# Reordering the last expert pair: weight stream order, PE, ACT and DVE schedules, and PSUM banks for its combine

A Trainium2 kernel in raw Bass, reviewed for correctness before it was run.

## The reference

~~~python
import jax, jax.numpy as jnp
from jax import lax
import numpy as np
D_MODEL = 1024
BATCH = 1
SEQ = 256
DEPTH = 1
DEC_BATCH = 8
DEC_SEQ = 8
PAST_LEN = 1024
PAGE_SIZE = 128
SWA_HEADS = 8
SWA_KV_HEADS = 2
SWA_HEAD_DIM = 64
SWA_GROUP = SWA_HEADS // SWA_KV_HEADS
WINDOW = 128
SWA_BLOCK = 128
ATTN_SCALE = SWA_HEAD_DIM ** -0.5
GLA_HEADS = 4
GLA_DK = 64
GLA_DV = 128
GLA_GATE_RANK = 16
GLA_GATE_NORM = 16.0
GLA_CHUNK = 16
GLA_SCALE = GLA_DK ** -0.5
A_WIDTH = SWA_HEADS * SWA_HEAD_DIM
KV_WIDTH = SWA_KV_HEADS * SWA_HEAD_DIM
GLA_K_WIDTH = GLA_HEADS * GLA_DK
B_WIDTH = GLA_HEADS * GLA_DV
IN_SPLITS = (A_WIDTH, KV_WIDTH, KV_WIDTH, GLA_K_WIDTH, GLA_K_WIDTH, B_WIDTH, GLA_GATE_RANK, B_WIDTH, D_MODEL, D_MODEL)
IN_WIDTH = sum(IN_SPLITS)
N_EXPERTS = 32
TOP_K = 4
D_FF = D_MODEL
SWIGLU_ALPHA = 1.702
SWIGLU_LIMIT = 7.0
MOE_BLOCK = 128
NORM_EPS = 1e-5
QK_EPS = 1e-6
NEG_INF = -1e30
kernel_name = "hybrid_swa_sink_gla_moe_step"
def rmsnorm(x, g, eps):
    xf = x.astype(jnp.float32)
    y = xf * lax.rsqrt(jnp.mean(xf * xf, axis=-1, keepdims=True) + eps)
    return (y * g.astype(jnp.float32)).astype(x.dtype)
def mixer_inputs(x, norm1, w_in, q_norm, k_norm, w_gk, b_gk):
    lead = x.shape[:-1]
    u = rmsnorm(x, norm1, NORM_EPS) @ w_in
    offsets = np.cumsum(IN_SPLITS)[:-1].tolist()
    qa, ka, va, qb, kb, vb, g_low, r_b, g_a, g_b = jnp.split(u, offsets, axis=-1)
    qa = rmsnorm(qa.reshape(*lead, SWA_HEADS, SWA_HEAD_DIM), q_norm, QK_EPS)
    ka = rmsnorm(ka.reshape(*lead, SWA_KV_HEADS, SWA_HEAD_DIM), k_norm, QK_EPS)
    va = va.reshape(*lead, SWA_KV_HEADS, SWA_HEAD_DIM)
    qb = qb.reshape(*lead, GLA_HEADS, GLA_DK) * GLA_SCALE
    kb = kb.reshape(*lead, GLA_HEADS, GLA_DK)
    vb = vb.reshape(*lead, GLA_HEADS, GLA_DV)
    log_a = (jax.nn.log_sigmoid((g_low @ w_gk + b_gk).astype(jnp.float32)) / GLA_GATE_NORM).reshape(*lead, GLA_HEADS, GLA_DK)
    return qa, ka, va, qb, kb, vb, log_a, r_b, g_a, g_b
def attend_with_sinks(s, v, sinks, eq):
    sink = sinks.astype(jnp.float32).reshape(SWA_KV_HEADS, SWA_GROUP, 1, 1)
    sink = jnp.broadcast_to(sink, s.shape[:-1] + (1,))
    p = jax.nn.softmax(jnp.concatenate([s, sink], axis=-1), axis=-1)[..., :-1]
    return jnp.einsum(eq, p.astype(v.dtype), v)
def swa_prompt(q, k, v, sinks):
    bsz, L = q.shape[:2]
    nb = L // SWA_BLOCK
    qb = q.reshape(bsz, nb, SWA_BLOCK, SWA_KV_HEADS, SWA_GROUP, SWA_HEAD_DIM)
    def band(t):
        tb = t.reshape(bsz, nb, SWA_BLOCK, SWA_KV_HEADS, SWA_HEAD_DIM)
        prev = jnp.pad(tb, ((0, 0), (1, 0), (0, 0), (0, 0), (0, 0)))[:, :-1]
        return jnp.concatenate([prev, tb], axis=2)
    kb, vb = band(k), band(v)
    s = jnp.einsum('bnqkgd,bnckd->bnkgqc', qb, kb, preferred_element_type=jnp.float32) * ATTN_SCALE
    qi = jnp.arange(SWA_BLOCK)[:, None]
    ci = jnp.arange(2 * SWA_BLOCK)[None, :]
    dist = SWA_BLOCK + qi - ci
    band_mask = (dist >= 0) & (dist < WINDOW)
    key_pos = jnp.arange(nb)[:, None, None] * SWA_BLOCK + ci[None] - SWA_BLOCK
    mask = band_mask[None] & (key_pos >= 0)
    s = jnp.where(mask[None, :, None, None], s, NEG_INF)
    o = attend_with_sinks(s, vb, sinks, 'bnkgqc,bnckd->bnqkgd')
    return o.reshape(bsz, L, A_WIDTH)
def swa_sample(q, k, v, cache_k, cache_v, sinks):
    bsz, L = q.shape[:2]
    w = cache_k.shape[1]
    keys = jnp.concatenate([cache_k.astype(k.dtype), k], axis=1)
    vals = jnp.concatenate([cache_v.astype(v.dtype), v], axis=1)
    qg = q.reshape(bsz, L, SWA_KV_HEADS, SWA_GROUP, SWA_HEAD_DIM)
    s = jnp.einsum('bqkgd,bckd->bkgqc', qg, keys, preferred_element_type=jnp.float32) * ATTN_SCALE
    dist = w + jnp.arange(L)[:, None] - jnp.arange(w + L)[None, :]
    mask = (dist >= 0) & (dist < WINDOW)
    s = jnp.where(mask, s, NEG_INF)
    o = attend_with_sinks(s, vals, sinks, 'bkgqc,bckd->bqkgd').reshape(bsz, L, A_WIDTH)
    return o, keys[:, -w:], vals[:, -w:]
def gla_chunked(q, k, v, log_a, s0):
    out_dtype = v.dtype
    bsz, L, nh, dk = q.shape
    dv = v.shape[-1]
    c = GLA_CHUNK if L % GLA_CHUNK == 0 else L
    n = L // c
    def chunks(t):
        t = t.astype(jnp.float32)
        return jnp.moveaxis(t.reshape(bsz, n, c, *t.shape[2:]), 1, 0)
    causal = jnp.tril(jnp.ones((c, c), dtype=bool))[None, :, :, None, None]
    def step(s, inp):
        qc, kc, vc, gc = inp
        b = jnp.cumsum(gc, axis=1)
        o_inter = jnp.einsum('bthk,bhkv->bthv', qc * jnp.exp(b), s)
        rel = jnp.where(causal, b[:, :, None] - b[:, None, :], -jnp.inf)
        a = jnp.einsum('bthk,btshk,bshk->bhts', qc, jnp.exp(rel), kc)
        o_intra = jnp.einsum('bhts,bshv->bthv', a, vc)
        b_last = b[:, -1]
        s_new = jnp.exp(b_last)[..., None] * s + jnp.einsum('bshk,bshv->bhkv', kc * jnp.exp(b_last[:, None] - b), vc)
        return s_new, o_inter + o_intra
    s_final, o = lax.scan(step, s0.astype(jnp.float32), (chunks(q), chunks(k), chunks(v), chunks(log_a)))
    o = jnp.moveaxis(o, 0, 1).reshape(bsz, L, nh, dv)
    return o.astype(out_dtype), s_final
def expert_mlp(x, w1, b1, w2, b2):
    u = x @ w1 + b1
    x_glu = jnp.minimum(u[..., ::2], SWIGLU_LIMIT)
    x_lin = jnp.clip(u[..., 1::2], -SWIGLU_LIMIT, SWIGLU_LIMIT)
    return (x_glu * jax.nn.sigmoid(SWIGLU_ALPHA * x_glu) * (x_lin + 1.0)) @ w2 + b2
def moe(h, w_router, b_router, w1, b1, w2, b2):
    lead = h.shape[:-1]
    x2 = h.reshape(-1, D_MODEL)
    T = x2.shape[0]
    logits = jnp.dot(x2, w_router, preferred_element_type=jnp.float32) + b_router.astype(jnp.float32)
    top_v, top_e = lax.top_k(logits, TOP_K)
    gate = jax.nn.softmax(top_v, axis=-1)
    flat_e = top_e.reshape(-1).astype(jnp.int32)
    flat_t = jnp.repeat(jnp.arange(T, dtype=jnp.int32), TOP_K)
    flat_g = gate.reshape(-1)
    order = jnp.argsort(flat_e)
    se = flat_e[order]
    counts = jnp.bincount(flat_e, length=N_EXPERTS).astype(jnp.int32)
    padded = (counts + MOE_BLOCK - 1) // MOE_BLOCK * MOE_BLOCK
    pad_end = jnp.cumsum(padded)
    pad_start = pad_end - padded
    start = jnp.cumsum(counts) - counts
    dest = pad_start[se] + jnp.arange(T * TOP_K, dtype=jnp.int32) - start[se]
    n_rows = -(-(T * TOP_K + N_EXPERTS * (MOE_BLOCK - 1)) // MOE_BLOCK) * MOE_BLOCK
    n_blocks = n_rows // MOE_BLOCK
    row_tok = jnp.full((n_rows,), T, jnp.int32).at[dest].set(flat_t[order])
    row_g = jnp.zeros((n_rows,), jnp.float32).at[dest].set(flat_g[order])
    blk_e = jnp.minimum(jnp.searchsorted(pad_end, jnp.arange(n_blocks, dtype=jnp.int32) * MOE_BLOCK, side='right'), N_EXPERTS - 1)
    x_pad = jnp.concatenate([x2, jnp.zeros((1, D_MODEL), x2.dtype)], axis=0)
    xb = x_pad[row_tok].reshape(n_blocks, MOE_BLOCK, D_MODEL)
    def expert_block(args):
        xe, e = args
        return expert_mlp(xe, w1[e], b1[e], w2[e], b2[e])
    yb = lax.map(expert_block, (xb, blk_e)).reshape(n_rows, D_MODEL)
    y = jax.ops.segment_sum(yb.astype(jnp.float32) * row_g[:, None], row_tok, num_segments=T + 1)[:T]
    return y.astype(h.dtype).reshape(*lead, D_MODEL)
def block_output(x, oa, ob, r_b, g_a, g_b, gla_norm, w_a, w_b, w_o, norm2, w_router, b_router, w1, b1, w2, b2):
    ob = rmsnorm(ob, gla_norm, NORM_EPS).reshape(*x.shape[:-1], B_WIDTH) * jax.nn.silu(r_b)
    merged = jax.nn.sigmoid(g_a) * (oa @ w_a) + jax.nn.sigmoid(g_b) * (ob @ w_b)
    h = x + merged @ w_o
    return h + moe(rmsnorm(h, norm2, NORM_EPS), w_router, b_router, w1, b1, w2, b2)
def decoder_layer(x_p, x_s, cache_k, cache_v, s_gla, norm1, w_in, q_norm, k_norm, sinks, w_gk, b_gk,
                  gla_norm, w_a, w_b, w_o, norm2, w_router, b_router, w1, b1, w2, b2):
    mix_w = (norm1, w_in, q_norm, k_norm, w_gk, b_gk)
    out_w = (gla_norm, w_a, w_b, w_o, norm2, w_router, b_router, w1, b1, w2, b2)
    qa, ka, va, qb, kb, vb, la, rb, ga, gb = mixer_inputs(x_p, *mix_w)
    oa = swa_prompt(qa, ka, va, sinks)
    s0 = jnp.zeros((x_p.shape[0], GLA_HEADS, GLA_DK, GLA_DV), jnp.float32)
    ob, s_p = gla_chunked(qb, kb, vb, la, s0)
    y_p = block_output(x_p, oa, ob, rb, ga, gb, *out_w)
    k_p, v_p = ka[:, -WINDOW:], va[:, -WINDOW:]
    qa, ka, va, qb, kb, vb, la, rb, ga, gb = mixer_inputs(x_s, *mix_w)
    oa, k_s, v_s = swa_sample(qa, ka, va, cache_k, cache_v, sinks)
    ob, s_s = gla_chunked(qb, kb, vb, la, s_gla)
    y_s = block_output(x_s, oa, ob, rb, ga, gb, *out_w)
    return y_p, y_s, (k_p, v_p, s_p, k_s, v_s, s_s)
def setup_inputs(seed: int = 0) -> dict:
    key = jax.random.key(seed)
    ks = jax.random.split(key, 32)
    def nrm(k, shape, scale):
        return jax.random.normal(k, shape, jnp.float32) * scale
    win = min(WINDOW, PAST_LEN)
    return {
        "x_prompt": nrm(ks[0], (BATCH, SEQ, D_MODEL), 1.0),
        "x_sample": nrm(ks[1], (DEC_BATCH, DEC_SEQ, D_MODEL), 1.0),
        "cache_swa_k": nrm(ks[2], (DEPTH, DEC_BATCH, win, SWA_KV_HEADS, SWA_HEAD_DIM), 1.0),
        "cache_swa_v": nrm(ks[3], (DEPTH, DEC_BATCH, win, SWA_KV_HEADS, SWA_HEAD_DIM), 1.0),
        "state_gla": nrm(ks[4], (DEPTH, DEC_BATCH, GLA_HEADS, GLA_DK, GLA_DV), 1.0),
        "norm1": 1.0 + nrm(ks[5], (DEPTH, D_MODEL), 0.01),
        "w_in": nrm(ks[6], (DEPTH, D_MODEL, IN_WIDTH), D_MODEL ** -0.5),
        "q_norm": 1.0 + nrm(ks[7], (DEPTH, SWA_HEAD_DIM), 0.01),
        "k_norm": 1.0 + nrm(ks[8], (DEPTH, SWA_HEAD_DIM), 0.01),
        "sinks": nrm(ks[9], (DEPTH, SWA_HEADS), 0.5),
        "w_gk": nrm(ks[10], (DEPTH, GLA_GATE_RANK, GLA_K_WIDTH), GLA_GATE_RANK ** -0.5),
        "b_gk": nrm(ks[11], (DEPTH, GLA_K_WIDTH), 0.01),
        "gla_norm": 1.0 + nrm(ks[12], (DEPTH, GLA_DV), 0.01),
        "w_a": nrm(ks[13], (DEPTH, A_WIDTH, D_MODEL), A_WIDTH ** -0.5),
        "w_b": nrm(ks[14], (DEPTH, B_WIDTH, D_MODEL), B_WIDTH ** -0.5),
        "w_o": nrm(ks[15], (DEPTH, D_MODEL, D_MODEL), D_MODEL ** -0.5),
        "norm2": 1.0 + nrm(ks[16], (DEPTH, D_MODEL), 0.01),
        "w_router": nrm(ks[17], (DEPTH, D_MODEL, N_EXPERTS), D_MODEL ** -0.5),
        "b_router": nrm(ks[18], (DEPTH, N_EXPERTS), 0.01),
        "w1": nrm(ks[19], (DEPTH, N_EXPERTS, D_MODEL, 2 * D_FF), D_MODEL ** -0.5),
        "b1": nrm(ks[20], (DEPTH, N_EXPERTS, 2 * D_FF), 0.01),
        "w2": nrm(ks[21], (DEPTH, N_EXPERTS, D_FF, D_MODEL), D_FF ** -0.5),
        "b2": nrm(ks[22], (DEPTH, N_EXPERTS, D_MODEL), 0.01),
    }
def reference(x_prompt, x_sample, cache_swa_k, cache_swa_v, state_gla, norm1, w_in, q_norm, k_norm, sinks,
              w_gk, b_gk, gla_norm, w_a, w_b, w_o, norm2, w_router, b_router, w1, b1, w2, b2):
    y_p, y_s = x_prompt, x_sample
    states = []
    for l in range(DEPTH):
        y_p, y_s, st = decoder_layer(
            y_p, y_s, cache_swa_k[l], cache_swa_v[l], state_gla[l],
            norm1[l], w_in[l], q_norm[l], k_norm[l], sinks[l], w_gk[l], b_gk[l],
            gla_norm[l], w_a[l], w_b[l], w_o[l], norm2[l], w_router[l], b_router[l],
            w1[l], b1[l], w2[l], b2[l])
        states.append(st)
    swa_k_prompt = jnp.stack([st[0] for st in states])
    swa_v_prompt = jnp.stack([st[1] for st in states])
    gla_state_prompt = jnp.stack([st[2] for st in states])
    swa_k_sample = jnp.stack([st[3] for st in states])
    swa_v_sample = jnp.stack([st[4] for st in states])
    gla_state_sample = jnp.stack([st[5] for st in states])
    return (y_p, y_s, swa_k_prompt, swa_v_prompt, gla_state_prompt, swa_k_sample, swa_v_sample, gla_state_sample)
_drawn_inputs = setup_inputs
def setup_inputs(seed=0):
    import zlib
    import numpy as np
    out = dict(_drawn_inputs(seed))
    spreads = {}
    factors = {'q_norm': 7.651,
     'k_norm': 5.986,
     'sinks': 35.031,
     'b_gk': 13.007,
     'b1': 8.0,
     'b2': 8.0,
     'gla_norm': 2.897}
    for name, (base, spread) in spreads.items():
        noise = np.random.default_rng([zlib.crc32(name.encode()), seed]).standard_normal(out[name].shape)
        drawn = base * np.exp(spread * noise) if base else spread * noise
        out[name] = __import__('jax').numpy.asarray(drawn.astype(out[name].dtype))
    for name, factor in factors.items():
        out[name] = (out[name] * factor).astype(out[name].dtype)
    return out
~~~

## The kernel before

This version passed the check below.

Parts that the change does not touch are left out, as marked.

~~~python
from contextlib import ExitStack
import numpy as np
import concourse.bass as bass
from concourse import mybir
F32 = mybir.dt.float32
I32 = mybir.dt.int32
U32 = mybir.dt.uint32
ALU = mybir.AluOpType
ACT = mybir.ActivationFunctionType
AX = mybir.AxisListType
P = 128
D = 1024
KD = D // P
PROMPT, NSEQ, TSEQ = 256, 8, 8
T = PROMPT + NSEQ * TSEQ
TILES = [(0, 128), (128, 128), (256, 64)]
ROUTED = (2, 0, 1)
HEADS, KVH, HD = 8, 2, 64
GROUP = HEADS // KVH
GH, GDK, GDV, RANK = 4, 64, 128, 16
PAIRS = GH // 2
CHUNK = 32
NCH = PROMPT // CHUNK
CPT = P // CHUNK
EXPERTS, TOPK, FF = 32, 4, 1024
SLOTS = 64
PASSES = T // SLOTS
KF = FF // P
NORM_EPS, QK_EPS, NEG = 1e-5, 1e-6, -1e30
SCALE = 0.125
GATE_NORM = 16.0
C_Q, C_K, C_V, C_QB, C_KB, C_VB = 0, 512, 640, 768, 1024, 1280
C_GLOW, C_RB, C_GA, C_GB = 1792, 1808, 2320, 3344
UNIT = 256
W_UNITS = [C_K, C_Q, C_Q + UNIT, C_QB, C_KB, C_VB, C_VB + UNIT] + [C_RB + UNIT * i for i in range(2)] \
    + [C_GA + UNIT * i for i in range(4)] + [C_GB + UNIT * i for i in range(4)]
NU = len(W_UNITS)
RING = 20
FIRST_SLOT, STREAM_SLOTS = 6, 6
ROOM_ORDER = [0, 12, 16, 4, 8]
ROOMS = len(ROOM_ORDER)
TILE_ORDER = [("k", 0)] + [("va", t) for t in range(3)] + [("q", j) for j in range(4)] \
    + [("qb", j) for j in range(2)] + [("kb", j) for j in range(2)] + [("glow", 0)] \
    + [("vb", t) for t in range(3)] + [("rb", j) for j in range(4)] \
    + [("ga", j) for j in range(8)] + [("gb", j) for j in range(8)]
FIRST_RB = 16
N_USES = ["n1_column", "vectors"] + [f"norm{j}" for j in range(5)] + ["keys"] + [f"attend{s}" for s in range(5)] \
    + [f"gkeys{t}" for t in range(3)] + [f"dv{h}" for h in range(GH)]
XY_USES = ["z"] + [f"scores{s}" for s in range(5)] + ["decays_p", "decays_s"] + [f"state{w}" for w in range(4)]
VW_USES = ["cache"] + [f"probs{s}" for s in range(5)] + ["gla_p", "gla_s"]
def use(uses, name):
    return uses.index(name) + 1
NORMED = [0, 4, 5, 6, 7]
def tiles_done(kind, j):
    return TILE_ORDER.index((kind, j)) + 1
def unit_done(m):
    last = [("va", 2), ("q", 3), ("q", 3), ("qb", 1), ("kb", 1), ("vb", 2), ("vb", 2)]
    return tiles_done(*last[m]) if m < len(last) else FIRST_RB + 2 * (m - 6)
CHUNKS = []
for _p in range(EXPERTS // 2):
    CHUNKS += [("w1", 2 * _p, h) for h in range(2)]
    if _p:
        CHUNKS += [("w2", 2 * _p - 1, 0)]
    CHUNKS += [("w1", 2 * _p + 1, h) for h in range(2)] + [("w2", 2 * _p, 0)]
CHUNKS += [("w2", EXPERTS - 1, 0)]
CHUNK_AT = {c: i for i, c in enumerate(CHUNKS)}
def halved(i):
    return i <= 3 * ROOMS or i >= len(CHUNKS) - 9
LANDED = {}
for _i in range(len(CHUNKS)):
    for _h in range(2 if halved(_i) else 1):
        if _h == 0 and _i in (0, ROOMS):
            continue
        LANDED[_i, _h] = 1 + max((n for (j, h), n in LANDED.items() if j % ROOMS == _i % ROOMS and h == _h), default=0)
CONST_AT, _at = {}, 0
for _name, _w in [("ident", 128), ("head_mean", 128), ("dv_mean", 128), ("before", 128), ("ones", 128),
                  ("band", 256), ("sample_mask", 384), ("gla_mask", 128), ("gla_smask", 64),
                  ("chunk_of", 2), ("seq_of", 4), ("head_of", 4), ("keep", 320), ("slot", 64),
                  ("expert", 32), ("twin", 128), ("before_s", 128), ("fold", 32)]:
    CONST_AT[_name] = (_at, _w)
    _at += _w
NCONST = _at
def constants():
    c = {n: np.zeros((P, w), np.float32) for n, (_, w) in CONST_AT.items()}
    p = np.arange(P)
    c["ident"][:] = np.eye(P)
    c["head_mean"][:] = (p[:, None] // HD == p[None] // HD) / HD
    c["dv_mean"][:] = 1.0 / GDV
    c["before"][:] = p[:, None] < p[None]
# ... lines 90 to 113 left out
def layer(nc: bass.Bass, x_prompt, x_sample, cache_k, cache_v, state_gla, norm1, w_in, q_norm, k_norm,
          sinks, w_gk, b_gk, gla_norm, w_a, w_b, w_o, norm2, w_router, b_router, w1, b1, w2, b2, consts,
          y_prompt, y_sample, k_prompt, v_prompt, s_prompt, k_sample, v_sample, s_sample):
    with ExitStack() as ctx:
        def sb(name, shape, dt=F32):
            return ctx.enter_context(nc.sbuf_tensor(name, shape, dt))
        def sem(name):
            return ctx.enter_context(nc.semaphore(name))
# ... lines 122 to 168 left out
        PT_ = PAIRS * T
# ... lines 170 to 222 left out
        ps = ctx.enter_context(nc.psum_tensor("ps", [P, 8, 512], F32))
        NB, XB, YB, VB_, WB = 3, 4, 5, 6, 7
# ... lines 225 to 291 left out
        def _(sp):
# ... lines 293 to 346 left out
            def load_part(n):
                at, part = early_parts[n]
                sp.dma_start(part, w1r[0, 0, 1][:, at:at + part.shape[1]]).then_inc(parts_in, 16)
            def load_ahead(k):
                _, e, h = CHUNKS[ROOMS]
# ... lines 352 to 415 left out
            HALF = EXPERTS // 2
            with sp.If(busiest > SLOTS):
                with sp.Fori(1, PASSES) as b:
# ... lines 419 to 423 left out
                    last_loads(EXPERTS * b)
                sp.wait_ge(comb_added, 3 * (HALF * PASSES + 1))
                sp.nop()
            for t in range(3):
                sp.wait_ge(half_added, t + 1)
                store_half(t, 0)
            for t in range(3):
                sp.wait_ge(comb_added, 3 * HALF + t + 1)
                store_half(t, 1)
            sp.wait_ge(stores, 16 * 20)
# ... lines 434 to 484 left out
        def _(pe):
# ... lines 486 to 660 left out
            def turn_keys(t):
# ... lines 662 to 666 left out
                mm.then_inc(n_ready, 1)
            def state_steps(which):
                take(XY_USES, xy_freed, f"state{which}")
                pe.wait_ge(n_freed, use(N_USES, f"gkeys{min(which, 2)}"))
                t = min(which, 2)
                for j in range(PAIRS):
# ... lines 673 to 761 left out
            for m in range(KD):
                branch(wb_sb, obT, m, KD + m)
            def project_h(t, c, ks, last=False):
                t0, r = TILES[t]
                for k in ks:
# ... lines 767 to 775 left out
            def turn_h(t, part=0):
# ... lines 777 to 792 left out
                mm.then_inc(hnT_psum, 1)
            def logit_parts(t, steps=(0, 1)):
                t0, r = TILES[t]
                if t == 2:
# ... lines 797 to 801 left out
                else:
                    pe.wait_ge(hnT_ready, 4 if steps[-1] else 2)
                for step in steps:
                    for a in range(4):
# ... lines 806 to 833 left out
            def pick_part(half, t, last):
                for k in range(4):
                    at = 512 * half + P * k
                    mm = pe.matmul(ps[:, XB + half, P * k:P * k + P], hn[:, t, at:at + P], pick[:, t, :],
                                   start=False, stop=last and k == 3, skip_group_check=True)
                return mm
            def pick_sample():
                for k in range(4):
                    for half in range(2):
                        rows_ = slice(64 * half, 64 * half + 64)
                        pe.matmul(ps[:, XB + half, P * k:P * k + P], hn[rows_, 2, P * k:P * k + P], pick[rows_, 2, :],
                                  start=(k == 0), stop=False, skip_group_check=True)
            def first_parts(t, halves=(0, 1)):
                pe.wait_ge(h_ready, 3)
# ... lines 848 to 888 left out
            first_parts(2)
            logit_parts(1, (1,))
            first_parts(0, (0,))
            logits(1)
            first_parts(0, (1,))
            places(1, [2, 0])
            places(1, [1])
            first_parts(1)
            def count_tokens():
                for t, (_, r) in enumerate(TILES):
                    mm = pe.matmul(ps[0:1, NB, 96:128], const("ones")[0:r, 0:1], sel[0:r, t, :],
                                   start=(t == 0), stop=(t == 2))
                mm.then_inc(pos_psum, 1)
            def turn_dense_gates():
                pe.wait_ge(route_ready, 1)
                pe.wait_ge(lgt_freed, 3)
                for t, (t0, r) in enumerate(TILES):
                    mm = pe.transpose(ps[0:EXPERTS, 6, t0:t0 + r], gates[0:r, t, 0:EXPERTS], ident[0:r, 0:r])
                mm.then_inc(gT_psum, 1)
            def gather(p, added):
                pe.wait_ge(pick_ready, p + 3)
                if added is not None:
                    pe.wait_ge(comb_added, added)
                pick_sample()
                for half in range(2):
                    pick_part(half, 0, False)
                    pick_part(half, 1, True).then_inc(gather_done, 1)
            def up(n, which, again=None, first=False):
                if not first:
                    pe.wait_ge(u_copied, n)
                fresh = again is None and n == 0
                order = (2, 3, 0, 1, 4, 5, 6, 7) if fresh else range(KD)
                for at, k in enumerate(order):
                    if first and at == 4:
                        count_tokens()
                    if which == 0 and at % 4 == 0:
                        pe.wait_ge(xe_ready, n + 1 + at // 4)
                    stationary = xeT[:, k, SLOTS * which:SLOTS * (which + 1)]
                    if again is None:
                        i = CHUNK_AT["w1", n, k // 4]
                        slot = ROOM_ORDER[i % ROOMS] + k % 4
                        if fresh and k < 2:
                            if k:
                                pe.wait_ge(parts_in, 16 * len(early_parts))
                            else:
                                pe.wait_ge(early_in, 16)
                        elif i == ROOMS and k % 4 == 0:
                            pe.wait_ge(ahead_in, 32)
                        elif k % 2 == 0 and (i, k % 4 // 2) in LANDED:
                            pe.wait_ge(chunk_in[i % ROOMS][k % 4 // 2], 16 * LANDED[i, k % 4 // 2])
                    else:
                        slot = k
                        pe.wait_ge(w1_in[k], 16 * again + 16)
                    parts = [(0, ring[:, slot, :])]
                    if fresh and k < 2:
                        parts = early_parts if k else [(0, early)]
                    for c0, part in parts:
                        columns = part.rearrange("p (j q x) -> p q j x", q=4, x=4)
                        into = slice(c0 // 4, (c0 + part.shape[1]) // 4)
                        for q in range(4):
                            o = 64 * (q % 2)
                            mm = pe.matmul(ps[o:o + 64, q // 2, into].rearrange("p (j x) -> p j x", x=4),
                                           stationary, columns[:, q], start=(at == 0), stop=(at == KD - 1),
                                           skip_group_check=fresh)
                    mm.then_inc(w1_used, 1)
            def turn(n, first=False):
                pe.wait_ge(u_copied, n + 1)
                if not first:
                    pe.wait_ge(lin_biased, n)
                elif n == 0:
                    pe.wait_ge(count_ready, 1)
# ... lines 960 to 965 left out
            def down_end(c, part, loads=None):
                main, j = loads is None, 2 * c + part
                slot = ROOM_ORDER[CHUNK_AT["w2", EXPERTS - 1, 0] % ROOMS] + j if main else j
                for f in range(4 * part, 4 * part + 4):
                    if f % 2 == 0:
                        pe.wait_ge(w2_last[4 * c + f // 2], 16 if main else 16 * loads + 16)
                    for a in range(2):
                        at = 512 * (f % 4) + 256 * a
                        mm = pe.matmul(ps[64 * a:64 * a + 64, 7 - c, 0:256], hT[:, 1, order_of(f), :],
                                       ring[:, slot, at:at + 256], start=(f == 0), stop=(f == KF - 1), skip_group_check=True)
                mm.then_inc(w2_used, 1)
            def combine_end(p, c, tiles):
                for t in tiles:
                    t0, r = TILES[t]
                    out = ps[:, (0, XB)[c] + t, :] if t < 2 else ps[64 * c:64 * c + 64, 2 + c, :]
                    pe.matmul(out, gpickT[:, t0:t0 + r], y_sb[:, 512 * c:512 * c + 512], start=True, stop=True
                              ).then_inc(comb_done if c else half_done, 1)
            def down(n, which, loads=None, first=False, last=False, steps=range(KF)):
                pe.wait_ge(h_act, n + 1)
                if not first:
                    pe.wait_ge(y_copied, n)
                for f in steps:
                    if loads is None:
                        i = CHUNK_AT["w2", n, 0]
                        slot = ROOM_ORDER[i % ROOMS] + f // 2
                        if f % 4 == 0 and (i, f // 4) in LANDED:
# ... lines 992 to 1000 left out
                    for c in range(2):
                        mm = pe.matmul(ps[64 * c:64 * c + 64, 6, :], hT[:, which, order_of(f), :],
                                       ring[:, slot, D * (f % 2) + 512 * c:D * (f % 2) + 512 * c + 512],
                                       start=(f == 0), stop=(f == KF - 1))
                    if f % 2:
                        mm.then_inc(w2_used, 1)
            def turn_gates(p):
                pe.wait_ge(gpick_ready, p + 1)
                pe.wait_ge(xe_ready, 2 * p + 2)
                for t, (t0, r) in enumerate(TILES):
                    mm = pe.transpose(ps[:, 7, t0:t0 + r], gpick[0:r, t, :], ident[0:r, 0:r])
                mm.then_inc(gpT_done, 1)
# ... lines 1013 to 1017 left out
            def add_biases(t, bank):
                if t == 1:
                    pe.wait_ge(comb_added, 1)
                else:
                    pe.wait_ge(b2_in, 16)
                t0, r = TILES[t]
                spread(bank, t, gateT[:, t0:t0 + r], b2r)
            def combine(c, t, bank):
                if bank == XB:
                    pe.wait_ge(comb_added, c)
                t0, r = TILES[t]
                spread(bank, t, gpickT[:, t0:t0 + r], [y_sb[:, 0:512], y_sb[:, 512:D]])
            def body(p, again=None, loads=None, first=False):
                main = again is None
                fresh = first and main
                if first and not main:
                    gather(p, 3 * p + 3)
                up(2 * p, 0, again, first=fresh)
                if not first:
                    down(2 * p - 1, 1, loads)
                elif main:
                    turn_dense_gates()
                turn(2 * p, first=fresh)
                if not first:
                    pe.wait_ge(y_copied, 2 * p)
                    pe.wait_ge(gpT_copied, p)
                    combine(3 * p, 0, XB)
                elif main:
                    pe.wait_ge(gT_copied, 1)
                    add_biases(0, XB)
                up(2 * p + 1, 1, None if main else again + 1)
                if not first:
                    combine(3 * p + 1, 1, XB)
                elif main:
                    add_biases(1, XB)
                pe.wait_ge(lin_biased, 2 * p + 1)
                if not first:
                    combine(3 * p + 2, 2, 2)
                elif main:
                    add_biases(2, 2)
                down(2 * p, 0, None if main else loads + 1, first=fresh)
                pe.wait_ge(comb_added, 3 * p + 3)
                turn(2 * p + 1)
                turn_gates(p)
                gather(p + 1, 3 * p + 3)
            def last_body(p, again=None, loads=None, b=None):
                main = again is None
                up(2 * p, 0, again)
                down(2 * p - 1, 1, loads)
                turn(2 * p)
                pe.wait_ge(y_copied, 2 * p)
                pe.wait_ge(gpT_copied, p)
                combine(3 * p, 0, XB)
                combine(3 * p + 1, 1, 0)
                pe.wait_ge(lin_biased, 2 * p + 1)
                combine(3 * p + 2, 2, 2)
                turn_gates(p)
                pe.wait_ge(comb_added, 3 * p + 2)
                up(2 * p + 1, 1, None if main else again + 1)
                down(2 * p, 0, None if main else loads + 1, steps=range(2))
                pe.wait_ge(comb_added, 3 * p + 3)
                turn(2 * p + 1)
                down(2 * p, 0, None if main else loads + 1, steps=range(2, KF))
                pe.wait_ge(h_act, 2 * p + 2)
                pe.wait_ge(gpT_copied, p + 1)
                pe.wait_ge(u_copied, 2 * p + 2)
                pe.wait_ge(lin_biased, 2 * p + 2)
                down_end(0, 0, b)
                down_end(0, 1, b)
                pe.wait_ge(y_copied, 2 * p + 1)
                down_end(1, 0, b)
                pe.wait_ge(y_half_copied, 1 if main else b + 1)
                combine_end(p, 0, (0, 1))
                down_end(1, 1, b)
                combine_end(p, 0, (2,))
                pe.wait_ge(y_copied, 2 * p + 2)
                combine_end(p, 1, (0, 1, 2))
            HALF = EXPERTS // 2
            for p in range(HALF - 1):
                body(p, first=p == 0)
            last_body(HALF - 1)
            pe.wait_ge(count_ready, 1)
            busiest = pe.value_load(most[0:1, 0:1], min_val=0, max_val=T)
            with pe.If(busiest > SLOTS):
                with pe.Fori(0, PASSES - 1) as b:
                    body(HALF * b + HALF, EXPERTS * b, (EXPERTS - 1) * b, first=True)
                    with pe.Fori(1, HALF - 1) as i:
                        body(HALF * b + HALF + i, EXPERTS * b + 2 * i, (EXPERTS - 1) * b + 2 * i)
# ... lines 1106 to 1109 left out
        def _(act):
            steps = [0]
            def link(ins):
                steps[0] += 1
                ins.then_inc(act_steps, 1)
                act.wait_ge(act_steps, steps[0])
            act.dma_start(norm1_row[:, :], norm1.rearrange("l (k p) -> (l k) p", p=P)).then_inc(norm1_in, 16)
            for t in (1, 2):
# ... lines 1118 to 1254 left out
            def root_h(t):
# ... lines 1256 to 1259 left out
                for half in range(2 if t < 2 else 1):
                    at = slice(512 * half, 512 * half + 512)
                    out = nc.scalar.activation(hn[:, t, at].rearrange("p (k q) -> p q k", q=P),
                                               acc[:, t, at].rearrange("p (q k) -> p q k", k=4), ACT.Copy,
                                               scale=small[:, 52 + t:53 + t])
                out.then_inc(hn_ready, 1)
# ... lines 1266 to 1293 left out
            for t in ROUTED:
                exps_top(t)
            def copy_u(n, first=False):
                act.wait_ge(w1_used, KD * n + KD)
                if not first:
                    act.wait_ge(ut_done, n)
                nc.scalar.copy(u_sb[:, :, :], ps[:, 0:2, :]).then_inc(u_copied, 1)
            def gate_sigmoid(n, first=False):
                act.wait_ge(glu_ready, n + 1)
                if not first:
                    act.wait_ge(h_act, n)
                nc.scalar.activation(sig, glu, ACT.Sigmoid, scale=1.702).then_inc(sig_ready, 1)
            def copy_y(n, which, combined):
                act.wait_ge(w2_used, 4 * n + 4)
                act.wait_ge(comb_done, combined)
                rows_ = slice(SLOTS * which, SLOTS * which + SLOTS)
                nc.scalar.copy(y_sb[rows_, 0:512], ps[0:64, 6, :])
                nc.scalar.copy(y_sb[rows_, 512:D], ps[64:128, 6, :]).then_inc(y_copied, 1)
            def copy_y_end(n, combined):
                act.wait_ge(comb_done, combined)
                for c in range(2):
                    act.wait_ge(w2_used, 4 * n + 2 * c + 2)
                    for a in range(2):
                        at = 512 * c + 256 * a
                        out = nc.scalar.copy(y_sb[64:128, at:at + 256], ps[64 * a:64 * a + 64, 7 - c, 0:256])
                    out.then_inc(y_copied if c else y_half_copied, 1)
            def copy_gates(p):
                act.wait_ge(gpT_done, p + 1)
                act.wait_ge(comb_done, 3 * p + 3)
                nc.scalar.copy(gpickT, ps[:, 7, 0:T]).then_inc(gpT_copied, 1)
            def body(p, first=False, main=False):
                copy_u(2 * p, first=first and main)
                if not first:
                    copy_y(2 * p - 1, 1, 3 * p)
                elif main:
                    act.wait_ge(gT_psum, 1)
                    nc.scalar.copy(gateT[:, :], ps[0:EXPERTS, 6, 0:T]).then_inc(gT_copied, 1)
                gate_sigmoid(2 * p, first=first and main)
                copy_u(2 * p + 1)
                copy_y(2 * p, 0, 3 * p + 3)
                copy_gates(p)
                gate_sigmoid(2 * p + 1)
            def last_body(p):
                copy_u(2 * p)
                copy_y(2 * p - 1, 1, 3 * p)
                gate_sigmoid(2 * p)
                copy_gates(p)
                copy_u(2 * p + 1)
                gate_sigmoid(2 * p + 1)
                copy_y(2 * p, 0, 3 * p + 3)
                copy_y_end(2 * p + 1, 3 * p + 3)
            HALF = EXPERTS // 2
            body(0, first=True, main=True)
            for i in range(1, HALF - 1):
                body(i)
            last_body(HALF - 1)
            act.wait_ge(count_ready, 1)
            busiest = act.value_load(most[0:1, 0:1], min_val=0, max_val=T)
            with act.If(busiest > SLOTS):
                with act.Fori(1, PASSES) as b:
                    body(HALF * b, first=True)
                    with act.Fori(1, HALF - 1) as i:
                        body(HALF * b + i)
                    last_body(HALF * b + HALF - 1)
                act.nop()
            act.nop()
        @block.vector
        def _(dve):
            steps = [0]
            def link(ins):
                steps[0] += 1
                ins.then_inc(dve_steps, 1)
                dve.wait_ge(dve_steps, steps[0])
            def wide(ap, shape):
                return ap.broadcast_to(shape)
# ... lines 1369 to 1372 left out
            def mean_x(t):
                r = TILES[t][1]
                dve.wait_ge(ss_ready, t + 1)
                link(dve.tensor_scalar(small[0:r, 4 + t:5 + t], small[0:r, t:t + 1], 1.0 / D, NORM_EPS, ALU.mult, ALU.add))
                dve.reciprocal(small[0:r, 4 + t:5 + t], small[0:r, 4 + t:5 + t]).then_inc(inv_ms_ready, 1)
            def take_row(t):
# ... lines 1379 to 1393 left out
            for j in range(5):
                b = j % 2
                dve.wait_ge(n_ready, use(N_USES, f"norm{j}"))
                if j >= 2:
                    dve.wait_ge(qk_done, j - 1)
                dve.tensor_scalar(rstd_qk[:, b, :], ps[:, NB, 0:T], QK_EPS, None, ALU.add).then_inc(n_freed, 1)
                dve.wait_ge(n_freed, use(N_USES, f"norm{j}"))
                dve.reciprocal(rstd_qk[:, b, :], rstd_qk[:, b, :]).then_inc(var_ready, 1)
# ... lines 1402 to 1417 left out
            link(dve.tensor_tensor(sink_s[:, :, :], sinkc[:, :].rearrange("p (g h) -> p g h", g=KVH),
                                   wide(const("head_of").unsqueeze(1), [P, KVH, GROUP]), ALU.mult))
            link(dve.tensor_reduce(small[:, 36:38], sink_s[:, :, :], AX.X, ALU.add))
            link(dve.tensor_copy(sinkr[:, 2, :].rearrange("p (g h) -> p g h", g=KVH),
                                 wide(small[:, 36:38].unsqueeze(2), [P, KVH, 2])))
# ... lines 1423 to 1501 left out
            def mask_keys(t):
# ... lines 1503 to 1506 left out
                else:
                    dve.tensor_tensor(kB[:, t, :, :], wide(ps[:, NB, 0:256].unsqueeze(1), [P, 2, 256]),
                                      wide(const("chunk_of").unsqueeze(2), [P, 2, 256]), ALU.mult).then_inc(n_freed, 1)
            def step_states(which):
                dve.wait_ge(xy_ready, use(XY_USES, f"state{which}"))
                if which == 2:
                    dve.wait_ge(s0_in, 16)
# ... lines 1514 to 1573 left out
            for h in range(GH):
                merge_a(h + 1)
                dve.wait_ge(n_ready, use(N_USES, f"dv{h}"))
                dve.tensor_scalar(rstd_o[:, h, :], ps[:, NB, 0:T], NORM_EPS, None, ALU.add).then_inc(n_freed, 1)
                dve.wait_ge(n_freed, use(N_USES, f"dv{h}"))
                dve.reciprocal(rstd_o[:, h, :], rstd_o[:, h, :]).then_inc(varo_ready, 1)
# ... lines 1580 to 1585 left out
            for m in range(KD):
# ... lines 1587 to 1589 left out
                dve.wait_ge(mg_freed, u + 1)
                dve.tensor_tensor(xnT[:, m, :], gaT[:, m, :], gbT[:, m, :], ALU.add).then_inc(merged_ready, 1)
            def add_h(t, a, b, nth):
                bank = (XB, VB_ + a // 512, 1)[t]
# ... lines 1594 to 1619 left out
            def choose(t):
# ... lines 1621 to 1623 left out
                dve.scalar_tensor_tensor(lg[t], ps[:, 0, 0:EXPERTS], small[:, 52 + t:53 + t], b_rt[:, :],
                                         ALU.mult, ALU.add).then_inc(lgt_freed, 1)
                dve.wait_ge(lgt_freed, nth)
                link(dve.max(top8[t], lg[t]))
# ... lines 1628 to 1634 left out
            def placed(t):
# ... lines 1636 to 1638 left out
                dve.scalar_tensor_tensor(place[:, t, 0:EXPERTS], ps[:, NB, 0:EXPERTS], 1.0, sel[:, t, :],
                                         ALU.add, ALU.mult).then_inc(placed_freed, 1)
                dve.wait_ge(placed_freed, nth)
                dve.tensor_tensor(pick[:, t, :].rearrange("p (e s) -> p e s", e=2), slots_of(2),
# ... lines 1643 to 1690 left out
            def pick_tokens(p, e):
# ... lines 1692 to 1695 left out
                last.then_inc(pick_ready, 1)
            def pick_gates(p, e, fresh=False):
                if not fresh:
                    dve.wait_ge(gpT_done, p)
                for which in range(2):
                    for t, (_, r) in enumerate(TILES):
                        last = dve.tensor_scalar(gpick[0:r, t, SLOTS * which:SLOTS * (which + 1)],
                                                 const("slot", r),
                                                 place[0:r, t, bass.ds(e + which, 1)],
                                                 gates[0:r, t, bass.ds(e + which, 1)], ALU.is_equal, ALU.mult)
                last.then_inc(gpick_ready, 1)
            def take_tokens(p, fresh=False):
                if not fresh:
                    dve.wait_ge(w1_used, 2 * KD * p)
                else:
                    dve.wait_ge(n2_in, 16)
                for half in range(2):
                    dve.wait_ge(gather_done, 2 * p + half + 1)
                    dve.tensor_tensor(xeT[:, 4 * half:4 * half + 4, :], ps[:, XB + half, :].rearrange("p (k s) -> p k s", k=4),
                                      wide(n2_cols[:, 4 * half:4 * half + 4].unsqueeze(2), [P, 4, P]), ALU.mult
                                      ).then_inc(xe_ready, 1)
            def swiglu(n, e, which, fresh=False):
                dve.wait_ge(ut_done, n + 1)
                if not fresh:
                    dve.wait_ge(h_act, n)
                dve.tensor_tensor(glu, ps[:, 2, :].rearrange("p (f t) -> p f t", f=KF),
                                  wide(b1T[:, bass.ds(e, 1), 0, :].rearrange("p a f -> p (a f)").unsqueeze(2), [P, KF, SLOTS]),
                                  ALU.add).then_inc(glu_biased, 1)
                dve.wait_ge(glu_biased, n + 1)
                dve.tensor_scalar(glu, glu, 7.0, None, ALU.min).then_inc(glu_ready, 1)
                dve.tensor_tensor(lin, ps[:, 3, :].rearrange("p (f t) -> p f t", f=KF),
                                  wide(b1T[:, bass.ds(e, 1), 1, :].rearrange("p a f -> p (a f)").unsqueeze(2), [P, KF, SLOTS]),
                                  ALU.add).then_inc(lin_biased, 1)
                dve.wait_ge(lin_biased, n + 1)
                dve.tensor_scalar(lin, lin, 7.0, -7.0, ALU.min, ALU.max).then_inc(lin_ready, 1)
                dve.wait_ge(lin_ready, n + 1)
                dve.scalar_tensor_tensor(lin, lin, 1.0, glu, ALU.add, ALU.mult).then_inc(prod_ready, 1)
                dve.wait_ge(prod_ready, n + 1)
                dve.wait_ge(sig_ready, n + 1)
                if not fresh:
                    dve.wait_ge(w2_used, 4 * (n - 1))
                dve.tensor_tensor(hT[:, which, :, :], lin, sig, ALU.mult).then_inc(h_act, 1)
            def add(c, t, bank=XB):
                dve.wait_ge(comb_done, c + 1)
                if t < 2:
                    dve.tensor_tensor(acc[:, t, :], acc[:, t, :],
                                      ps[:, bank:bank + 2, :].rearrange("p a b -> p (a b)"), ALU.add).then_inc(comb_added, 1)
                else:
                    dve.tensor_tensor(acc[:, t, 0:512], acc[:, t, 0:512], ps[:, bank, :], ALU.add).then_inc(comb_added, 1)
            def body(p, i, first=False, main=False, last=False):
                fresh = first and main
                if first:
                    take_tokens(p, fresh)
                if fresh:
                    weigh()
                    count()
                pick_gates(p, 2 * i, fresh)
                if not last:
                    pick_tokens(p + 1, 2 * i + 2)
                swiglu(2 * p, 2 * i, 0, fresh)
                if not first or main:
                    for t in range(3):
                        add(3 * p + t, t, (XB, 0 if last else XB, 2)[t])
                swiglu(2 * p + 1, 2 * i + 1, 1)
                if not last:
                    take_tokens(p + 1)
            def tail(p, c0):
                for c in range(2):
                    for t in range(3):
                        if c:
                            dve.wait_ge(comb_done, 3 * p + t + 1)
                        else:
                            dve.wait_ge(half_done, c0 + t + 1)
                        if t < 2:
                            into, bank = acc[:, t, 512 * c:512 * c + 512], ps[:, (0, XB)[c] + t, :]
                        else:
                            into, bank = acc[64 * c:64 * c + 64, 2, 0:512], ps[64 * c:64 * c + 64, 2 + c, :]
                        dve.tensor_tensor(into, into, bank, ALU.add).then_inc(comb_added if c else half_added, 1)
            HALF = EXPERTS // 2
            body(0, 0, first=True, main=True)
            for i in range(1, HALF - 1):
                body(i, i)
            body(HALF - 1, HALF - 1, last=True)
            tail(HALF, 0)
            busiest = dve.value_load(most[0:1, 0:1], min_val=0, max_val=T)
            with dve.If(busiest > SLOTS):
                with dve.Fori(1, PASSES) as b:
                    dve.tensor_scalar(const("slot"), const("slot"), float(SLOTS), None, ALU.add).then_inc(slots_moved, 1)
                    dve.wait_ge(slots_moved, b)
                    pick_tokens(HALF * b, 0)
# ... lines 1786 to 1790 left out
_INS = ["x_prompt", "x_sample", "cache_swa_k", "cache_swa_v", "state_gla", "norm1", "w_in", "q_norm", "k_norm",
        "sinks", "w_gk", "b_gk", "gla_norm", "w_a", "w_b", "w_o", "norm2", "w_router", "b_router", "w1", "b1",
        "w2", "b2"]
_OUTS = [(1, 256, 1024), (8, 8, 1024), (1, 1, 128, 2, 64), (1, 1, 128, 2, 64), (1, 1, 4, 64, 128),
         (1, 8, 128, 2, 64), (1, 8, 128, 2, 64), (1, 8, 4, 64, 128)]
def kernel(**inputs):
    import concourse.bacc as bacc
    from concourse.bass_utils import run_bass_kernel_spmd
    nc = bacc.Bacc("TRN2", target_bir_lowering=False, num_devices=1, dynamic_dma_scratch_size=4096)
    arrays, args = {}, []
    for name in _INS + ["consts"]:
        a = constants() if name == "consts" else np.ascontiguousarray(inputs[name])
        arrays[f"in_{name}"] = a
        args.append(nc.dram_tensor(f"in_{name}", a.shape, mybir.dt.from_np(a.dtype), kind="ExternalInput").ap())
    for i, shape in enumerate(_OUTS):
        args.append(nc.dram_tensor(f"out_{i}", shape, F32, kind="ExternalOutput").ap())
# ... lines 1807 to 1810 left out
~~~

## The change

The last pair of experts is rescheduled so that less serial work remains at the end of the MoE stage. The down projection of the previous expert now runs first, and its `w2` chunk moves ahead in `CHUNKS`. The first half of `up(2 * p, 0)` covers the copy of that result, and the three combines of the previous pair are issued between the two halves of `up`. The second combine moves from banks 0 and 1 to banks 6 and 7, so the open up-projection keeps banks 0 and 1, and ACT and DVE follow the new order.

~~~diff
--- before.py
+++ after.py
@@ -57,10 +57,12 @@
     last = [("va", 2), ("q", 3), ("q", 3), ("qb", 1), ("kb", 1), ("vb", 2), ("vb", 2)]
     return tiles_done(*last[m]) if m < len(last) else FIRST_RB + 2 * (m - 6)
 CHUNKS = []
 for _p in range(EXPERTS // 2):
+    if _p == EXPERTS // 2 - 1:
+        CHUNKS += [("w2", 2 * _p - 1, 0)]
     CHUNKS += [("w1", 2 * _p, h) for h in range(2)]
-    if _p:
+    if 0 < _p < EXPERTS // 2 - 1:
         CHUNKS += [("w2", 2 * _p - 1, 0)]
     CHUNKS += [("w1", 2 * _p + 1, h) for h in range(2)] + [("w2", 2 * _p, 0)]
 CHUNKS += [("w2", EXPERTS - 1, 0)]
 CHUNK_AT = {c: i for i, c in enumerate(CHUNKS)}
@@ -912,14 +914,15 @@
                 pick_sample()
                 for half in range(2):
                     pick_part(half, 0, False)
                     pick_part(half, 1, True).then_inc(gather_done, 1)
-            def up(n, which, again=None, first=False):
+            def up(n, which, again=None, first=False, steps=range(KD)):
                 if not first:
                     pe.wait_ge(u_copied, n)
                 fresh = again is None and n == 0
                 order = (2, 3, 0, 1, 4, 5, 6, 7) if fresh else range(KD)
-                for at, k in enumerate(order):
+                for at in steps:
+                    k = order[at]
                     if first and at == 4:
                         count_tokens()
                     if which == 0 and at % 4 == 0:
                         pe.wait_ge(xe_ready, n + 1 + at // 4)
@@ -1061,22 +1064,22 @@
                 turn_gates(p)
                 gather(p + 1, 3 * p + 3)
             def last_body(p, again=None, loads=None, b=None):
                 main = again is None
-                up(2 * p, 0, again)
                 down(2 * p - 1, 1, loads)
-                turn(2 * p)
+                up(2 * p, 0, again, steps=range(4))
                 pe.wait_ge(y_copied, 2 * p)
                 pe.wait_ge(gpT_copied, p)
                 combine(3 * p, 0, XB)
-                combine(3 * p + 1, 1, 0)
-                pe.wait_ge(lin_biased, 2 * p + 1)
+                combine(3 * p + 1, 1, 6)
+                pe.wait_ge(lin_biased, 2 * p)
                 combine(3 * p + 2, 2, 2)
+                up(2 * p, 0, again, steps=range(4, KD))
+                pe.wait_ge(comb_added, 3 * p + 3)
                 turn_gates(p)
-                pe.wait_ge(comb_added, 3 * p + 2)
+                turn(2 * p)
                 up(2 * p + 1, 1, None if main else again + 1)
                 down(2 * p, 0, None if main else loads + 1, steps=range(2))
-                pe.wait_ge(comb_added, 3 * p + 3)
                 turn(2 * p + 1)
                 down(2 * p, 0, None if main else loads + 1, steps=range(2, KF))
                 pe.wait_ge(h_act, 2 * p + 2)
                 pe.wait_ge(gpT_copied, p + 1)
@@ -1333,12 +1336,12 @@
                 copy_y(2 * p, 0, 3 * p + 3)
                 copy_gates(p)
                 gate_sigmoid(2 * p + 1)
             def last_body(p):
+                copy_y(2 * p - 1, 1, 3 * p)
                 copy_u(2 * p)
-                copy_y(2 * p - 1, 1, 3 * p)
+                copy_gates(p)
                 gate_sigmoid(2 * p)
-                copy_gates(p)
                 copy_u(2 * p + 1)
                 gate_sigmoid(2 * p + 1)
                 copy_y(2 * p, 0, 3 * p + 3)
                 copy_y_end(2 * p + 1, 3 * p + 3)
@@ -1751,12 +1754,15 @@
                     count()
                 pick_gates(p, 2 * i, fresh)
                 if not last:
                     pick_tokens(p + 1, 2 * i + 2)
-                swiglu(2 * p, 2 * i, 0, fresh)
+                if not last:
+                    swiglu(2 * p, 2 * i, 0, fresh)
                 if not first or main:
                     for t in range(3):
-                        add(3 * p + t, t, (XB, 0 if last else XB, 2)[t])
+                        add(3 * p + t, t, (XB, 6 if last else XB, 2)[t])
+                if last:
+                    swiglu(2 * p, 2 * i, 0, fresh)
                 swiglu(2 * p + 1, 2 * i + 1, 1)
                 if not last:
                     take_tokens(p + 1)
             def tail(p, c0):
~~~

## The check

The check is the build for the chip, then a run in the instruction-level simulator with its race detector on. The run must end, and the outputs must be finite and agree with the reference within bounds. The ways it can end:

A. it passes
B. a data race: two accesses to the same memory (SBUF, PSUM or DRAM) that nothing orders, a PSUM bank conflict among them
C. a semaphore race: a wait that different increments can meet, or an increment or clear that is not ordered with a wait and can change what the wait sees
D. deadlock or hang: instructions wait on each other for ever, whether the build finds the cycle, the simulator stops, or the run times out
E. NaN or inf turns up in an output or on the way
F. wrong values: finite, but they differ from the reference by more than the check allows
G. a read of memory that was never written or still holds another tile's data, or an access out of bounds
H. the build refuses the kernel: no space, an operand or instruction that the hardware rules do not allow, or a check of the builder such as low-precision accumulation
I. the chip stops the program with an error

## The review, before the run

For the main pass `p = 15` in `last_body`.

**Banks 4 and 5 (least trusted).** `gather(p, ...)` at the end of `body(14)` writes bank `XB` for half 0 and bank `XB + 1` for half 1. DVE reads them in `take_tokens(15)`, one instruction per half, each ending in `.then_inc(xe_ready, 1)`. The value 31 says that bank 4 has been read; only 32 says it of bank 5.

`combine(45, 0, XB)` writes both banks, since `add` reads `ps[:, bank:bank + 2, :]` for `t < 2`. Before the change the whole `up(30, 0)` preceded it, so PE had passed `pe.wait_ge(xe_ready, n + 1 + at // 4)` at `at == 4`, which is 32. Now only `steps=range(4)` precedes it, and that waits for 31. The wait for 32 sits in `steps=range(4, KD)`, after all three combines.

The other waits before this combine do not replace it:
- `h_act >= 30` in `down(29)` comes from `swiglu(29)`, which DVE runs before `take_tokens(15)`.
- `y_copied >= 30` comes from ACT, after PE's own `w2_used` and `comb_done`.
- `comb_added >= 45` is met by the adds of DVE `body(14)`, also before `take_tokens(15)`.
- `u_copied >= 30` is an ACT event over earlier work, and the chunk waits should depend only on weight slots.

`turn_gates(p)` does wait for 32, but it too follows the combines. Nothing orders DVE's read of bank 5 before PE's write of it. By time the read should end long before, because `down(29)` and half an `up` lie between, so values would be right. A detector that follows semaphore order should still report the pair.

**Banks 6 and 7.** `combine(46, 1, 6)` is safe: bank 6 was read before `y_copied` 30 and bank 7 before `gpT_copied` 15. `turn_gates(15)` rewrites bank 7 after `comb_added >= 48`, so the add has read it. `down(30)` reuses bank 6 after the same wait.

**Bank 2.** `lin_biased >= 30` covers the bias reads of `swiglu(29)`. `turn(30)` follows `comb_added >= 48`. Safe.

**Banks 0 and 1.** The up group stays open across the combines, which use other banks. `start=(at == 0)` and `stop=(at == KD - 1)` still hold across the split. Safe.

**Deadlock.** DVE now adds before `swiglu(30)`, and PE issues the combines before waiting for 48. ACT copies y, then u after eight `w1_used`, then the gates; PE runs `turn_gates` before `turn`. No cycle.

**Weight stream.** Chunks 89 to 95 become w2 29, w1 30 (two), w1 31 (two), w2 30, w2 31. With five rooms their predecessors are w1 28 h1, w2 27, w1 29 h0, w1 29 h1, w2 28, w2 29 and w1 30 h0. Each is used in time, and `LANDED` is recomputed. The SP code is not shown; a fixed order there would be a risk, above all in the rerun passes. The mean load is 40 tokens per expert against 64 slots, so those passes probably do not run.

**SBUF reuse.** `y_sb`, `gpickT`, `hT`, `u_sb` and `sig` keep their waits (`comb_done`, `w2_used`, `ut_done`, `h_act`). The trip counts of `w1_used`, `w2_used` and `comb_added` are unchanged.

**Numerics and shapes.** The arithmetic and operand shapes are unchanged, and `order[at]` works on a `range`.

Chances: A 17%, B 73%, C 2%, D 4%, E 0.5%, F 1.5%, G 1%, H 0.5%, I 0.5%.
Forecast: B.

## The result

The version failed with a data race.

~~~text
PsumBankConflict: PSUM bank conflict (core 0): PE WRITE(ps) and the earlier DVE READ(ps) both use PSUM bank 5, partitions 0-31, and nothing orders them: the earlier instruction is DVE instruction #639 and engine PE is only synchronized with DVE instructions through #638. Two engines may not access one 2048-byte PSUM bank within the same 32-partition quadrant at the same time, reads included and whether or not their bytes overlap (here partitions 0-127 on DVE and 0-127 on PE): the bank is one single-ported RAM per partition and the hardware does not arbitrate. On trn2 the NEFF runs to completion and NRT reports TRAINIUM_NC_ERROR_TYPE_PSUM_COLLISION (NRT_EXEC_COMPLETED_WITH_ERR, code 1004), a colliding read can return corrupted data and a colliding Activation or DVE write is mostly dropped; measured for every pairing of a PE write, an Activation read or write and a DVE read or write in one block, clean across quadrants and across banks. Order the two with a semaphore wait, or put them on different banks. (neuron-cc's scheduler fences such pairs, in a pass concourse does not run; Tile serializes the accesses to each PSUM bank.)
Prior Instruction I-7288 : DVE TensorTensor wait:S[gather_done]>=32 out=[dt.float32@hnT_set+512:[[2560, 128], [1, 512]]] in=[dt.float32@ps_set+2560:[[4096, 128], [1, 512]], dt.float32@n2_cols_set+4:[[8, 128], [1, 4], [0, 128]]] op=AluOpType.mult  update:S[xe_ready]++1
Current Instruction I-4366 :  PE Matmult out=[dt.float32@ps_set+2560:[[4096, 128], [1, 512]]] in=[dt.float32@xnT_set+512:[[2560, 128], [1, 512]], dt.float32@cst_set+1024:[[2186, 128], [1, 128]]] start_tensor_calc=True stop_tensor_calc=True tile_size=(128, 128) tile_position=(0, 0)  update:S[comb_done]++1
~~~

## The repair

A later version passed the same check. Against the failing version:

~~~diff
--- before.py
+++ after.py
@@ -1063,18 +1063,19 @@
                 turn(2 * p + 1)
                 turn_gates(p)
                 gather(p + 1, 3 * p + 3)
             def last_body(p, again=None, loads=None, b=None):
                 main = again is None
                 down(2 * p - 1, 1, loads)
                 up(2 * p, 0, again, steps=range(4))
                 pe.wait_ge(y_copied, 2 * p)
                 pe.wait_ge(gpT_copied, p)
+                pe.wait_ge(xe_ready, 2 * p + 2)
                 combine(3 * p, 0, XB)
                 combine(3 * p + 1, 1, 6)
                 pe.wait_ge(lin_biased, 2 * p)
                 combine(3 * p + 2, 2, 2)
                 up(2 * p, 0, again, steps=range(4, KD))
                 pe.wait_ge(comb_added, 3 * p + 3)
                 turn_gates(p)
                 turn(2 * p)
                 up(2 * p + 1, 1, None if main else again + 1)
~~~

## Why

**The fault.** In `last_body(15)` of the main pass, PE's combine overwrites PSUM bank 5 without having waited for DVE's last read of that bank.

The reader is `take_tokens(15)`, which DVE runs at the end of `body(14)`. For each `half` it waits with `dve.wait_ge(gather_done, 2 * p + half + 1)`, reads `ps[:, XB + half, :]` and increments `xe_ready`. For `half` 0 the wait is 31, the bank is 4 and `xe_ready` becomes 31. For `half` 1 the wait is 32, the bank is 5 and `xe_ready` becomes 32. The prior instruction in the message carries `wait:S[gather_done]>=32`, input `ps_set+2560` (5 × 512 fp32, so bank 5) and update `S[xe_ready]++1`. It is the `half` 1 read.

The writer has output `ps_set+2560`, 512 columns, and update `S[comb_done]++1`. In `last_body` after the change, `combine(3 * p, 0, XB)` is the `combine` call that writes banks 4 and 5, since `combine(3 * p + 1, 1, 6)` uses 6 and 7 and `combine(3 * p + 2, 2, 2)` is placed at bank 2. `combine_end(p, 1, (0, 1, 2))` also writes bank 5 and increments `comb_done`, but PE issues it after `steps=range(4, KD)`, whose wait for 32 orders it. The body of `spread` is left out, but `add` reads `ps[:, bank:bank + 2, :]`, which fixes the pair of banks.

`up` waits with `pe.wait_ge(xe_ready, n + 1 + at // 4)`. With `n = 30` that is 31 at `at == 0` and 32 at `at == 4`. Before the change all of `up(2 * p, 0, again)` preceded the combine, so 32 had been seen. The split puts `steps=range(4)` before the combine and `steps=range(4, KD)` after it, so PE has seen only 31. "engine PE is only synchronized with DVE instructions through #638", with the read at #639, agrees with that.

No other wait shown covers it:
- `h_act >= 30` and `comb_added >= 45` are reached by DVE instructions before `take_tokens(15)`.
- `y_copied >= 30` and `gpT_copied >= 15` come from ACT, over work that does not depend on this read.

**The repair.** `pe.wait_ge(xe_ready, 2 * p + 2)` stands directly before the combine. With `p = 15` it waits for 32, the increment carried by the bank 5 read itself. That is a real order, so it cures the fault and does not merely silence the check.

It cannot add a cycle. `take_tokens(15)` needs `gather_done` 32 from `gather(15)` and `w1_used` 240 from `up` through `n = 29`. PE issues both before `last_body`. The formula equals the one inside `up` at `at == 4`, whose later wait is now redundant. The repair diff is this one line, and the version with it passed.

The new `CHUNKS` order, the move of the second combine to banks 6 and 7, `lin_biased` lowered to `2 * p`, and the new ACT and DVE order stayed as they were. They did not cause this report.

**Not settled.** The run stopped at this first report. Whether `If(busiest > SLOTS)` was ever taken is not shown, so the reordered rerun passes may be untested.

## On a chip

Possibly, but nothing shown proves it: the Trainium skill, in "PSUM — Partial Sum Buffer", says that PE writing a bank while VectorE reads it in the same quadrant is not arbitrated, raises a collision error (status 1004) and can corrupt the read. In the code, `down(29)`, half of an `up` and the wait for `y_copied` lie between PE's `gather(15)`, which the read waits for, and the write, so the read has probably ended by then, but only timing says so. No chip run is shown.

## The review in hindsight

The review was right in letter and in place. The deciding step was to treat `xe_ready` as two separate facts, "The value 31 says that bank 4 has been read; only 32 says it of bank 5", and to ask which value PE has seen after `steps=range(4)`. It then tried most of the other waits before the combine one by one, `h_act` and `comb_added` against the position of `take_tokens(15)` in DVE order, but its list leaves out `gpT_copied >= 15`. The message shows exactly this pair: `gather_done>=32` and `xe_ready` on the reader, `comb_done` on the writer, bank 5.

It also judged that by time the read should be over before the write. It rightly did not let that decide, since the check follows semaphore order. One route was left partly open: "the chunk waits should depend only on weight slots" rests on SP code that is left out. The tool's statement that PE is synchronized only through #638 closes it.

## What to carry to other kernels

When a loop is split so that other work runs between its parts, list the semaphore waits inside the loop and see which of them now come after that work. A wait placed for one operand may also have been the only thing that ordered a PSUM bank's reuse. Where a counter rises once per half of a buffer, work out which value covers each bank. A read that is probably finished is not ordered: the check here reported the pair because no wait tied them together.
